# A change to a kernel

A Trainium2 kernel in Tile for eight cores. Each change is traced through the code before it is run; then its result is given, and at the end why.

## The inputs

From the reference program:

~~~python
D_MODEL = 1024
BATCH = 1
SEQ = 256
DEPTH = 1
DEC_BATCH = 1
DEC_SEQ = 512
PAST_LEN = 128
HEAD_DIM = 64
N_Q_HEADS = 8
N_KV_HEADS = 2
GQA_GROUP = N_Q_HEADS // N_KV_HEADS
ATTN_WIDTH = N_Q_HEADS * HEAD_DIM
KV_WIDTH = N_KV_HEADS * HEAD_DIM
WINDOW = 128
BLOCK = 128
ROPE_DIM = HEAD_DIM // 4
ROPE_THETA = 500000.0
HYENA_WIDTH = D_MODEL // 2
HYENA_ORDER = 2
SHORT_CONV = 3
FILTER_EMB = 33
FILTER_HIDDEN = 64
N_DIRS = 2
FILTER_OUT = N_DIRS * HYENA_ORDER * HYENA_WIDTH
DECAY_PCT_SHORT = 0.3
DECAY_PCT_LONG = 1.5
DECAY_TARGET = 1e-2
DECAY_SHIFT = 0.05
D_FF = 4 * D_MODEL
NORM_EPS = 1e-6
Q_END = ATTN_WIDTH
K_END = Q_END + KV_WIDTH
V_END = K_END + KV_WIDTH
HY_END = V_END + (HYENA_ORDER + 1) * HYENA_WIDTH
IN_PROJ_WIDTH = HY_END + 2 * D_MODEL
NEG_INF = -1e30
kernel_name = 'hybrid_swa_hyena_adaln_encoder'
~~~

The reference program's inputs, by name, type and shape, before any split over the cores:

~~~text
x_prompt: bfloat16 [1, 256, 1024]
x_sample: bfloat16 [1, 512, 1024]
c_prompt: bfloat16 [1, 1024]
c_sample: bfloat16 [1, 1024]
w_ada: bfloat16 [1, 1024, 6144]
b_ada: bfloat16 [1, 6144]
norm1_g: bfloat16 [1, 1024]
w_in: bfloat16 [1, 1024, 4352]
attn_sink: bfloat16 [1, 8]
conv_w: bfloat16 [1, 3, 1536]
conv_b: bfloat16 [1, 1536]
filt_w1: bfloat16 [1, 33, 64]
filt_b1: bfloat16 [1, 64]
filt_freq1: bfloat16 [1, 64]
filt_w2: bfloat16 [1, 64, 64]
filt_b2: bfloat16 [1, 64]
filt_freq2: bfloat16 [1, 64]
filt_w3: bfloat16 [1, 64, 2048]
hyena_bias: bfloat16 [1, 2, 512]
w_attn_o: bfloat16 [1, 512, 1024]
w_hyena_o: bfloat16 [1, 512, 1024]
w_out: bfloat16 [1, 1024, 1024]
norm2_g: bfloat16 [1, 1024]
w_up: bfloat16 [1, 1024, 4096]
w_down: bfloat16 [1, 4096, 1024]
w_ada_final: bfloat16 [1024, 2048]
b_ada_final: bfloat16 [2048]
final_g: bfloat16 [1024]
~~~

## The kernel

This version passes the check below.

~~~python
import math
from contextlib import ExitStack
import numpy as np
import ml_dtypes
from concourse import mybir, bass
from concourse.libnrt import PhysicalAddress, get_dma_mask_from_physical, logical_to_physical_core_id
FP = mybir.dt.float32
BF = mybir.dt.bfloat16
ACT = mybir.ActivationFunctionType
ALU = mybir.AluOpType
AX = mybir.AxisListType
ALLC = ("core_a", "core_b", "hbm")
G = [list(range(8))]
EPS = 1e-6
def bc(ap, dim, n):
    shp = list(ap.shape)
    shp[dim] = n
    return ap.broadcast_to(shp)
def input_shard_spec():
    return {
        "c_sample": (None, ALLC),
        "c_prompt": (None, ALLC),
        "w_ada": (None, ALLC, None),
        "w_ada_final": (ALLC, None),
        "w_up": (None, None, ALLC),
        "w_down": (None, ALLC, None),
    }
def _tables():
    bf = ml_dtypes.bfloat16
    perm = np.concatenate([np.arange(0, 512, 2), np.arange(1, 512, 2)])
    t = np.arange(512, dtype=np.float64)
    k = np.arange(512, dtype=np.float64) + 0.5
    ang = 2 * np.pi * np.outer(t, k) / 1024.0
    c, s = np.cos(ang), np.sin(ang)
    def part(a):
        return np.ascontiguousarray(a.reshape(4, 128, -1).transpose(1, 0, 2))
    fwd = np.stack([part(c[perm]), part(s[perm])], axis=1)
    inv = np.stack([part(c.T), part(s.T)], axis=1)
    def zfeat(L):
        tt = np.linspace(0.0, 1.0, L, dtype=np.float32)[:, None]
        w = (2.0 * math.pi * np.arange(L, dtype=np.float32)[:, None] / L).astype(np.float32)
        fr = np.linspace(1e-4, 15, 16, dtype=np.float32)[None, :]
        return np.concatenate([tt, np.cos(fr * w), -np.sin(fr * w)], axis=-1), tt
    z5, t5 = zfeat(512)
    z2, t2 = zfeat(256)
    z = np.concatenate([z5[perm], z2], 0).T.astype(np.float32)
    zh = z.astype(bf)
    z = np.concatenate([zh, (z - zh.astype(np.float32)).astype(bf)], 0)
    tt = np.concatenate([t5[perm], t2], 0)
    mx, mn = math.log(1e-2) / 0.3, math.log(1e-2) / 1.5
    deltas = np.abs(np.linspace(mn, mx, 512, dtype=np.float32))
    dec = np.exp(-tt * deltas[None, :]) + 0.05
    dec = dec.reshape(6, 128, 8, 64).transpose(1, 2, 0, 3)
    inv_freq = 500000.0 ** (-np.arange(8, dtype=np.float32) * 2.0 / 16)
    pos = np.concatenate([np.arange(512), np.arange(256)]).astype(np.float32)
    a = inv_freq[:, None] * pos[None, :]
    rope = np.stack([np.concatenate([np.cos(a), np.cos(a)], 0),
                     np.concatenate([-np.sin(a), np.sin(a)], 0)], 1)
    ident = np.eye(128, dtype=np.float32)
    qi = np.arange(128)[:, None]
    kj = np.arange(128)[None, :]
    mprev = np.where(kj >= qi, 0.0, -1e30)
    mnext = np.where(kj <= qi, 0.0, -1e30)
    swap = np.zeros((128, 128), np.float32)
    for b in (0, 64):
        for i in range(16):
            swap[b + (i + 8) % 16, b + i] = 1.0
    misc = np.concatenate([ident, mprev, mnext, swap], 1)
    return dict(fwd=fwd.astype(bf), inv=inv.astype(bf), z=z, dec=np.ascontiguousarray(dec).astype(bf),
                rope=rope.astype(bf), misc=misc.astype(bf))
def kernel(tc, ins, outs):
    nc = tc.nc
    T = _tables()
    d_fwd = nc.inline_tensor(T["fwd"], name="k_fwd")
    d_inv = nc.inline_tensor(T["inv"], name="k_inv")
    d_z = nc.inline_tensor(T["z"], name="k_z")
    d_dec = nc.inline_tensor(T["dec"], name="k_dec")
    d_rope = nc.inline_tensor(T["rope"], name="k_rope")
    d_misc = nc.inline_tensor(T["misc"], name="k_misc")
    V, A, P, PE, S = nc.vector, nc.scalar, nc.gpsimd, nc.tensor, nc.sync
    SEQ = ((0, 0, 512), (1, 512, 256))
    def after(inst, other):
        tc.add_manual_dep(inst.ins, other.ins.name, mybir.DependencyInfo(mybir.DependencyClass.Sync, mybir.DependencyReason.DATA))
    ET = mybir.EngineType
    with ExitStack() as top, ExitStack() as stack:
        top.enter_context(tc.manual_schedule(engines={ET.PE, ET.DVE, ET.Activation, ET.Pool, ET.SP}))
        sb = top.enter_context(tc.sbuf_pool(name="sb", bufs=1))
        wk = top.enter_context(tc.sbuf_pool(name="wk", bufs=2))
        pool1 = stack.enter_context(tc.sbuf_pool(name="ph1", bufs=1))
        px = stack.enter_context(tc.psum_pool(name="px", bufs=3))
        pt = stack.enter_context(tc.psum_pool(name="pt", bufs=2))
        pa_ = stack.enter_context(tc.psum_pool(name="pat", bufs=3))
        def st(shape, dt, name):
            return sb.tile(shape, dt, name=name)
        def s1(shape, dt, name):
            return pool1.tile(shape, dt, name=name)
        cT = st([128, 2], BF, "cT")
        wada = pool1.tile([128, 2048], BF, name="wada", tag="wa")
        xw = pool1.tile([128, 6, 1024], BF, name="xw", tag="xw")
        xin = [xw[:, i] for i in range(6)]
        misc = st([128, 512], BF, "misc")
        ident, mprev, mnext, swap = (misc[:, 128 * i:128 * i + 128] for i in range(4))
        vrow, vrow2 = st([64, 128], BF, "vrow"), st([32, 128], BF, "vrow2")
        zt = s1([66, 768], BF, "zt")
        fw1 = st([66, 64], BF, "fw1")
        fvec = st([64, 4], BF, "fvec")
        fw2 = st([64, 64], BF, "fw2")
        fw3 = st([64, 4, 64], BF, "fw3")
        dec = s1([128, 6, 64], BF, "dec")
        cvr = st([4, 3, 64], BF, "cvr")
        cbr = st([128, 3, 64], BF, "cbr")
        fwdT = s1([128, 2, 4, 512], BF, "fwdT")
        invT = s1([128, 2, 4, 512], BF, "invT")
        hbias = st([128, 2, 64], BF, "hbias")
        wA = s1([128, 8, 128], BF, "wA")
        wB = s1([128, 8, 128], BF, "wB")
        wC = s1([128, 8, 128], BF, "wC")
        wG = s1([128, 8, 256], BF, "wG")
        rope = s1([128, 2, 768], BF, "rope")
        sink = st([128, 1], BF, "sink")
        x96 = st([96, 1024], BF, "x96")
        wo = st([128, 8, 1024], BF, "wo")
        wout = st([128, 8, 1024], BF, "wout")
        def xload(i, E):
            src = ins["x_sample"][0][128 * i:128 * i + 128] if i < 4 else ins["x_prompt"][0][128 * (i - 4):128 * (i - 3)]
            return E.dma_start(out=xin[i], in_=src)
        S.dma_start(out=cT[:, 0:1], in_=ins["c_sample"].rearrange("o p -> p o"))
        xload(0, A)
        S.dma_start(out=cT[:, 1:2], in_=ins["c_prompt"].rearrange("o p -> p o"))
        xload(1, A)
        S.dma_start(out=misc[:], in_=d_misc[:, :])
        for i, nme in enumerate(["filt_b1", "filt_freq1", "filt_b2", "filt_freq2"]):
            P.dma_start(out=fvec[:, i:i + 1], in_=ins[nme].rearrange("o p -> p o"))
        xload(2, S)
        for r in (0, 33):
            P.dma_start(out=fw1[r:r + 33], in_=ins["filt_w1"][0])
        S.dma_start(out=wada[:], in_=ins["w_ada"][0][:, 0:2048])
        xload(3, S)
        S.dma_start(out=zt[:], in_=d_z[:, :])
        P.dma_start(out=vrow[0:48, :], in_=ins["b_ada"].rearrange("o (g p) -> (o g) p", p=128))
        P.dma_start(out=vrow[48:56, :], in_=ins["norm1_g"].rearrange("o (g p) -> (o g) p", p=128))
        pid = S.partition_id()
        kvh = S.snap(pid // 4)
        win = ins["w_in"][0].rearrange("(k p) n -> p k n", p=128)
        HY = 768
        gated = S.dma_start(out=wA[:, :, 0:64], in_=win[:, :, bass.ds(pid * 64 + HY, 64)])
        S.dma_start(out=wA[:, :, 64:128], in_=win[:, :, bass.ds(pid * 64 + HY + 1024, 64)])
        S.dma_start(out=fw2[:], in_=ins["filt_w2"][0])
        S.dma_start(out=wC[:, :, 0:64], in_=win[:, :, bass.ds(kvh * 64 + 640, 64)])
        S.dma_start(out=wC[:, :, 64:128], in_=win[:, :, bass.ds(pid * 64 + HY + 512, 64)])
        xload(4, S)
        xload(5, S)
        cw3 = ins["conv_w"][0].rearrange("t (g c) -> t g c", g=3)
        cb3 = ins["conv_b"].rearrange("o (g c) -> o g c", g=3)
        S.dma_start(out=cvr[0:3], in_=cw3[:, :, bass.ds(pid * 64, 64)])
        S.dma_start(out=cvr[3:4], in_=cb3[:, :, bass.ds(pid * 64, 64)])
        S.dma_start(out=fw3[:], in_=ins["filt_w3"][0].rearrange("h (g c) -> h g c", g=4)[:, :, bass.ds(pid * 64, 64)])
        S.dma_start(out=dec[:], in_=d_dec[:, bass.ds(pid, 1), :, :].rearrange("p o j c -> p (o j) c"))
        S.dma_start(out=wB[:, :, 0:64], in_=win[:, :, bass.ds(pid * 64, 64)])
        S.dma_start(out=wB[:, :, 64:128], in_=win[:, :, bass.ds(kvh * 64 + 512, 64)])
        S.dma_start(out=cbr[:], in_=bc(cb3[:, :, bass.ds(pid * 64, 64)], 0, 128))
        S.dma_start(out=hbias[:], in_=bc(ins["hyena_bias"][:, :, bass.ds(pid * 64, 64)], 0, 128))
        S.dma_start(out=fwdT[:, 1], in_=d_fwd[:, 1])
        S.dma_start(out=fwdT[:, 0], in_=d_fwd[:, 0])
        P.memset(rope[:, 0], 1.0)
        P.memset(rope[:, 1], 0.0)
        S.dma_start(out=rope[0:16], in_=d_rope[:, :, :])
        S.dma_start(out=rope[64:80], in_=d_rope[:, :, :])
        S.dma_start(out=sink[:], in_=bc(ins["attn_sink"][:, bass.ds(pid, 1)], 0, 128))
        S.dma_start(out=invT[:, 0], in_=d_inv[:, 0])
        S.dma_start(out=invT[:, 1], in_=d_inv[:, 1])
        S.dma_start(out=wG[:], in_=win[:, :, bass.ds(pid * 256 + 2304, 256)])
        S.dma_start(out=vrow2[0:8, :], in_=ins["norm2_g"].rearrange("o (g p) -> (o g) p", p=128))
        S.dma_start(out=vrow2[8:16, :], in_=ins["final_g"].rearrange("(g p) -> g p", p=128))
        S.dma_start(out=vrow2[16:32, :], in_=ins["b_ada_final"].rearrange("(g p) -> g p", p=128))
        epst = st([128, 1], FP, "epst")
        V.memset(epst[:], EPS)
        mhalf = st([128, 1], FP, "mhalf")
        V.memset(mhalf[:], -0.5)
        ones = st([128, 128], BF, "ones")
        V.memset(ones[:], 1.0)
        uA = s1([128, 772], BF, "uA")
        uC = s1([128, 772], BF, "uC")
        for u in (uA, uC):
            V.memset(u[:, 0:1], 0.0)
            V.memset(u[:, 513:515], 0.0)
            V.memset(u[:, 771:772], 0.0)
        warm = st([128, 1], FP, "warm")
        A.activation(warm[:], epst[:], ACT.Silu)
        m1a = st([128, 8, 32], FP, "m1a")
        m2a = s1([128, 8, 96], FP, "m2a")
        GT = st([128, 8, 2, 96], BF, "GT")
        AH = st([128, 8, 96], BF, "AH")
        cc = stack.enter_context(tc.collective(replica_groups=G, shared_outs=[m1a[:], m2a[:], GT[:], AH[:]], sems=5))
        sems = list(cc.sems)
        def send(cc, sem, dst, src, **kw):
            inc = cc.remote_dma_broadcast_einops(dst, src, remote_sem=sem, **kw)
            cc.wait_inc(sem, inc, acquire=[dst])
        AG = dict(repeat="R p f -> S p R f")
        A2A = dict(rearrange="R p S c -> S p R c")
        cs = st([128, 2], BF, "cs")
        def mods_send(w, n, al, sem, E):
            ps = pt.tile([128, n, 2], FP, name="mp", tag="t")
            for j in range(n):
                PE.matmul(ps[:, j], w[:, 128 * j:128 * j + 128], cs[:], start=True, stop=True)
            mine = st([128, 2 * n], FP, al.name + "m")
            cp = (V.tensor_copy if E is V else A.copy)(mine[:], ps[:].rearrange("p n c -> p (n c)"))
            send(cc, sem, al[:], mine[:], **AG)
            return cp
        def mods_sum(n, al):
            res = st([128, n, 2], FP, al.name + "s")
            V.tensor_reduce(res[:].rearrange("p n c -> p (n c)"), al[:].rearrange("p r f -> p f r"), AX.X, ALU.add)
            return res
        def bc2(ap):
            return bc(ap.unsqueeze(2), 2, 2)
        ssq = [st([128, 1], FP, f"ssq{i}") for i in range(6)]
        rs1 = [st([128, 1], FP, f"rs1{i}") for i in range(6)]
        xp = {}
        ssqh = st([128, 1], FP, "ssqh")
        def square(i, E, sl=slice(0, 1024), acc=None):
            sqj = wk.tile([128, 1024], BF, name="sqj", tag="sqj", bufs=2)
            acc = ssq[i] if acc is None else acc
            if E is V:
                V.scalar_tensor_tensor(sqj[:, sl], xin[i][:, sl], 1.0, xin[i][:, sl], ALU.mult, ALU.mult, accum_out=acc[:])
            else:
                A.activation(sqj[:, sl], xin[i][:, sl], ACT.Square, accum_out=acc[:])
        def scale_a(i):
            V.tensor_scalar(ssq[i][:], ssq[i][:], 1.0 / 1024, EPS, ALU.mult, ALU.add)
            P.tensor_tensor(rs1[i][:], ssq[i][:], mhalf[:], ALU.pow)
        def scale_b(i):
            V.tensor_scalar(xin[i], xin[i], rs1[i][:], None, ALU.mult)
        def flip(i):
            for k in range(8):
                o = xp[k // 2][:, k % 2, 128 * i:128 * i + 128] if i < 4 else xp[4 + k // 4][:, k % 4, 128 * (i - 4):128 * (i - 3)]
                PE.transpose(o, xin[i][:, 128 * k:128 * k + 128], ident)
        h = s1([128, 8, 768], BF, "h")
        def modulate(sq, k, E):
            t0, n = SEQ[sq][1:]
            src = xp[k // 2][:, k % 2, :] if sq == 0 else xp[4 + k // 4][:, k % 4, :]
            if E is V:
                V.tensor_scalar(h[:, k, t0:t0 + n], src, a1[:, k, sq:sq + 1], m1[:, k, sq:sq + 1], ALU.mult, ALU.add)
            else:
                A.activation(h[:, k, t0:t0 + n], src, ACT.Identity, scale=a1[:, k, sq:sq + 1], bias=m1[:, k, sq:sq + 1])
        MAGIC = 12582912.0
        HV = (slice(0, 384), slice(384, 768))
        fu = s1([64, 768], FP, "fu")
        fr = s1([64, 768], FP, "fr")
        def fpre(pairs):
            res = []
            for sl in HV:
                ps = pa_.tile([64, 384], FP, name="fp", tag="a")
                for i, (lhs, rhs) in enumerate(pairs):
                    PE.matmul(ps[:], lhs, rhs[:, sl], start=(i == 0), stop=(i == len(pairs) - 1))
                res.append(ps)
            return res
        def farg(ps, bi):
            for sl, p in zip(HV, ps):
                A.activation(fu[:, sl], p[:], ACT.Identity, scale=fs[:, bi + 1:bi + 2], bias=fb[:, bi:bi + 1])
        def fred(hv=HV, E=V):
            for sl in hv:
                E.tensor_scalar(fr[:, sl], fu[:, sl], MAGIC, MAGIC, ALU.add, ALU.subtract)
                E.tensor_tensor(fu[:, sl], fu[:, sl], fr[:, sl], ALU.subtract)
        def fsin(o, hv=HV):
            for sl in hv:
                A.activation(o[:, sl], fu[:, sl], ACT.Sin, scale=2 * math.pi * (1 - 2e-7))
        def proj(w, sq, order=range(8), late=False):
            t0, n = SEQ[sq][1:]
            ps = (pa_ if late else pt).tile([128, 512], FP, name="pj", tag="a" if late else "t")
            for i, k in enumerate(order):
                PE.matmul(ps[:, 0:n], w[:, k], h[:, k, t0:t0 + n], start=(i == 0), stop=(i == 7))
            return ps[:, 0:n]
        A.activation(cs[:], cT[:], ACT.Silu)
        square(0, A)
        square(1, V)
        scale_a(0)
        scale_a(1)
        square(2, A)
        hot = pt.tile([128, 512], FP, name="hot", tag="t")
        for b in range(4):
            xp[b] = (px if b < 3 else pa_).tile([128, 2, 512], BF, name="xpa", tag="x" if b < 3 else "a")
        for _ in range(6):
            PE.matmul(hot[:], ident, misc[:], start=True, stop=True)
        scale_b(0)
        scale_a(2)
        scale_b(1)
        cp = mods_send(wada, 16, m1a, sems[0], V)
        after(gated, cp)
        flip(0)
        flip(1)
        fvf = st([64, 4], FP, "fvf")
        V.tensor_copy(fvf[:], fvec[:])
        fs = st([64, 4], FP, "fs")
        V.tensor_scalar(fs[:], fvf[:], 1.0 / (2 * math.pi), None, ALU.mult)
        fb = st([64, 4], FP, "fb")
        V.tensor_tensor(fb[:, 0:3], fvf[:, 0:3], fs[:, 1:4], ALU.mult)
        square(3, A, slice(0, 512))
        square(3, V, slice(512, 1024), ssqh)
        scale_b(2)
        f1 = fpre([(fw1[:], zt)])
        flip(2)
        V.tensor_tensor(ssq[3][:], ssq[3][:], ssqh[:], ALU.add)
        scale_a(3)
        farg(f1, 0)
        vp = pt.tile([128, 56], BF, name="vp", tag="t")
        PE.transpose(vp[:], vrow[0:56, :], ident[0:56, 0:56])
        vec = st([128, 88], FP, "vec")
        m1 = mods_sum(16, m1a)
        scale_b(3)
        V.tensor_copy(vec[:, 0:56], vp[:])
        flip(3)
        h1 = s1([64, 768], FP, "fh1")
        fred(HV[:1], P)
        V.tensor_tensor(m1[:], m1[:], bc2(vec[:, 0:16]), ALU.add)
        a1 = st([128, 8, 2], FP, "a1")
        V.scalar_tensor_tensor(a1[:], m1[:, 8:16], 1.0, bc2(vec[:, 48:56]), ALU.add, ALU.mult)
        h1h = s1([64, 768], BF, "h1h")
        h1l = s1([64, 768], BF, "h1l")
        KO = (2, 0, 3, 1, 4, 5, 6, 7)
        for k in KO:
            modulate(0, k, A if k in (0, 1, 6) else V)
        pA0 = proj(wA, 0, KO)
        cvp = pa_.tile([128, 8], BF, name="cvp", tag="a")
        PE.transpose(cvp[0:64, 0:4], cvr[:, 0, :], ident[0:4, 0:4])
        PE.transpose(cvp[64:128, 0:4], cvr[:, 2, :], ident[0:4, 0:4])
        PE.transpose(cvp[:, 4:8], cvr[:, 0:2, :].rearrange("t g c -> t (g c)"), ident[0:4, 0:4])
        pC0 = proj(wC, 0)
        square(5, A)
        fred(HV[1:], V)
        square(4, V)
        scale_a(4)
        scale_a(5)
        cv = st([128, 8], FP, "cv")
        V.tensor_copy(cv[:], cvp[:])
        w3pm = s1([64, 2, 128], BF, "w3pm")
        f3 = fw3[:].rearrange("h (d o) c -> h d (o c)", d=2)
        V.tensor_tensor(w3pm[:, 0], f3[:, 0], f3[:, 1], ALU.add)
        V.tensor_tensor(w3pm[:, 1], f3[:, 0], f3[:, 1], ALU.subtract)
        for hv in HV:
            fsin(h1, (hv,))
            fsin(h1h, (hv,))
            V.tensor_tensor(h1l[:, hv], h1[:, hv], h1h[:, hv], ALU.subtract)
        A.copy(uA[:, 1:513], pA0)
        scale_b(4)
        scale_b(5)
        f2 = fpre([(fw2[:], h1h), (fw2[:], h1l)])
        A.copy(uC[:, 1:513], pC0)
        farg(f2, 2)
        for b in range(2):
            xp[4 + b] = px.tile([128, 4, 256], BF, name="xpb", tag="x")
        flip(4)
        flip(5)
        dg = s1([128, 3, 128], BF, "dg")
        for i in range(3):
            V.tensor_scalar(dg[:, i], ident, cv[:, i:i + 1], None, ALU.mult)
        fred()
        h2f = s1([64, 768], BF, "fh2")
        KP = (0, 4, 1, 5, 2, 6, 3, 7)
        for k in KP:
            modulate(1, k, V if k > 3 else A)
        fsin(h2f)
        pB0 = proj(wB, 0)
        uB = s1([128, 768], BF, "uB")
        A.copy(uB[:, 0:512], pB0)
        A.activation(warm[0:64], h2f[:, 0:1], ACT.Exp)
        ah = st([128, 8, 96], BF, "ah")
        cC = s1([128, 770], BF, "cC")
        pr = slice(64, 128)
        def conv_c(a, n):
            d = cC[pr, a:a + n]
            A.activation(d, uC[pr, a + 1:a + 1 + n], ACT.Identity, scale=cv[pr, 5:6], bias=cv[pr, 7:8])
            V.scalar_tensor_tensor(d, uC[pr, a:a + n], cv[pr, 4:5], d, ALU.mult, ALU.add)
            V.scalar_tensor_tensor(d, uC[pr, a + 2:a + 2 + n], cv[pr, 6:7], d, ALU.mult, ALU.add)
        taps = pool1.tile([128, 6, 256], BF, name="taps", tag="wa")
        def tap(j2):
            ps = pa_.tile([128, 2, 256], FP, name="tp", tag="a")
            for jj in range(2):
                j = 2 * j2 + jj
                PE.matmul(ps[:, jj], h2f[:, 128 * j:128 * j + 128], w3pm[:].rearrange("h a b -> h (a b)"), start=True, stop=True)
            V.tensor_tensor(taps[:, 2 * j2:2 * j2 + 2].rearrange("p j (g c) -> p j g c", c=64),
                            ps[:].rearrange("p j (g c) -> p j g c", c=64),
                            bc(dec[:, 2 * j2:2 * j2 + 2].unsqueeze(2), 2, 4), ALU.mult)
        xv = s1([128, 6, 128], BF, "xv")
        def conv_mm(js):
            xvp = px.tile([128, 4, 128], FP, name="xvp", tag="x")
            a, b_ = js[0], js[-1] + 1
            for j in js:
                for i in range(3):
                    b = 256 * (j % 2) + j // 2 + i if j < 4 else 514 + 128 * (j - 4) + i
                    src = uA[:, b:b + 256 - j // 2:2] if j < 4 else uA[:, b:b + 128]
                    PE.matmul(xvp[:, j - a], src, dg[:, i], start=(i == 0), stop=(i == 2))
            V.tensor_tensor(xv[:, a:b_].rearrange("p j (g c) -> p j g c", g=2), xvp[:, 0:b_ - a].rearrange("p j (g c) -> p j g c", g=2),
                            bc(cbr[:, 0:3:2, :].unsqueeze(1), 1, b_ - a), ALU.add)
        hb = [wk.tile([128, 128], FP, name="hb", tag="hb") for _ in range(2)]
        for i, N in enumerate((1024, 512)):
            V.tensor_scalar(hb[i][:], hbias[:].rearrange("p o c -> p (o c)"), 2.0 / N, None, ALU.mult)
        for j2 in range(3):
            tap(j2)
        conv_mm(range(4))
        pA1 = proj(wA, 1, KP)
        A.copy(uA[:, 515:771], pA1)
        conv_c(0, 512)
        pC1 = proj(wC, 1)
        A.copy(uC[:, 515:771], pC1)
        pB1 = proj(wB, 1)
        A.copy(uB[:, 512:768], pB1)
        sink_f = st([128, 1], FP, "sinkf")
        nsink = st([128, 1], FP, "nsink")
        V.tensor_copy(sink_f[:], sink[:])
        V.tensor_scalar(nsink[:], sink_f[:], -1.0, None, ALU.mult)
        O = [st([96, 7, 512], BF, f"O{i}") for i in range(2)]
        for o in O:
            P.memset(o[:], 0.0)
        wad2 = pool1.tile([128, 6144], BF, name="wad2", tag="xw")
        S.dma_start(out=wad2[:, 0:2048], in_=ins["w_ada"][0][:, 2048:4096])
        S.dma_start(out=wad2[:, 2048:4096], in_=ins["w_ada"][0][:, 4096:6144])
        S.dma_start(out=wad2[:, 4096:6144], in_=ins["w_ada_final"][:, :])
        S.dma_start(out=wo[0:64], in_=ins["w_attn_o"][0].rearrange("(r p) n -> p r n", p=64))
        S.dma_start(out=wo[64:128], in_=ins["w_hyena_o"][0].rearrange("(r p) n -> p r n", p=64))
        S.dma_start(out=x96[0:64, :], in_=ins["x_sample"][0][bass.ds(pid * 64, 64), :])
        S.dma_start(out=x96[64:96, :], in_=ins["x_prompt"][0][bass.ds(pid * 32, 32), :])
        wout_l = []
        for i in range(2):
            wout_l.append(S.dma_start(out=wout[:, 4 * i:4 * i + 4], in_=ins["w_out"][0][512 * i:512 * i + 512].rearrange("(k p) n -> p k n", p=128)))
        spec = s1([128, 2, 6, 128], BF, "spec")
        def spectra(s0, nj, nk, j0, k0, N):
            for cs_ in (1, 0):
                ps = px.tile([128, 512], FP, name="sp", tag="x")
                for kc in range(nk):
                    for j in range(nj):
                        PE.matmul(ps[:, 128 * kc:128 * kc + 128], fwdT[:, cs_, j, 128 * kc:128 * kc + 128],
                                  taps[:, j0 + j, 128 * cs_:128 * cs_ + 128], start=(j == 0), stop=(j == nj - 1))
                src = ps[:, 0:128 * nk].rearrange("p (k c) -> p k c", c=128)
                if cs_:
                    A.activation(spec[:, 1, k0:k0 + nk], src, ACT.Copy, scale=2.0 / N)
                else:
                    V.scalar_tensor_tensor(spec[:, 0, k0:k0 + nk], src, 2.0 / N, bc(hb[s0][:].unsqueeze(1), 1, nk), ALU.mult, ALU.add)
        def forward(rhs):
            U = []
            for c_ in range(2):
                u = px.tile([128, 6, 64], FP, name="U", tag="x")
                for kc in range(6):
                    nj, j0, kk = (4, 0, kc) if kc < 4 else (2, 4, kc - 4)
                    for j in range(nj):
                        PE.matmul(u[:, kc], fwdT[:, c_, j, 128 * kk:128 * kk + 128], rhs(j0 + j),
                                  start=(j == 0), stop=(j == nj - 1))
                U.append(u)
            return U
        def multiply(U, o):
            t1 = wk.tile([128, 2, 6, 64], BF, name="t1", tag="t1")
            t2 = wk.tile([128, 2, 6, 64], BF, name="t2", tag="t2")
            Y = wk.tile([128, 2, 6, 64], BF, name="Y", tag="Y")
            for c_ in range(2):
                V.tensor_tensor(t1[:, c_], U[c_][:], spec[:, 0, :, 64 * o:64 * o + 64], ALU.mult)
                V.tensor_tensor(t2[:, c_], U[c_][:], spec[:, 1, :, 64 * o:64 * o + 64], ALU.mult)
            V.tensor_tensor(Y[:, 0], t1[:, 0], t2[:, 1], ALU.subtract)
            V.tensor_tensor(Y[:, 1], t1[:, 1], t2[:, 0], ALU.add)
            return Y
        qT = s1([64, 768], BF, "qT")
        kT = s1([64, 768], BF, "kT")
        swt = s1([128, 768], BF, "swt")
        def swap_mm(sq):
            t0, n = SEQ[sq][1:]
            sw = pt.tile([128, 512], FP, name="sw", tag="t")
            PE.matmul(sw[:, 0:n], swap, uB[:, t0:t0 + n], start=True, stop=True)
            return sw[:, 0:n]
        def rotate(sq, sw):
            t0, n = SEQ[sq][1:]
            sl = slice(t0, t0 + n)
            V.tensor_tensor(swt[:, sl], sw, rope[:, 1, sl], ALU.mult)
            V.tensor_tensor(uB[:, sl], uB[:, sl], rope[:, 0, sl], ALU.mult)
            V.tensor_tensor(qT[:, sl], uB[0:64, sl], swt[0:64, sl], ALU.add)
            V.tensor_tensor(kT[:, sl], uB[64:128, sl], swt[64:128, sl], ALU.add)
        att = {}
        def blocks_of(i):
            lo, hi = (0, 4) if i < 4 else (4, 6)
            return [b for b in (i - 1, i, i + 1) if lo <= b < hi]
        def att_m(i):
            bl = blocks_of(i)
            sc = pa_.tile([128, 512], FP, name="sc", tag="a")
            first = True
            for bi, b in enumerate(bl):
                if b != i:
                    PE.matmul(sc[:, 128 * bi:128 * bi + 128], ident, mprev if b < i else mnext, start=first, stop=False)
                    first = False
            att[i] = sc
        def att_a(i):
            bl = blocks_of(i)
            w = 128 * len(bl)
            sc = att[i]
            for bi, b in enumerate(bl):
                PE.matmul(sc[:, 128 * bi:128 * bi + 128], qT[:, 128 * i:128 * i + 128], kT[:, 128 * b:128 * b + 128],
                          start=False, stop=(bi == len(bl) - 1))
            mx = wk.tile([128, 1], FP, name="mx", tag="mx", bufs=4)
            V.tensor_reduce(mx[:], sc[:, 0:w], AX.X, ALU.max)
            nm = wk.tile([128, 1], FP, name="nm", tag="nm", bufs=4)
            V.tensor_scalar(nm[:], mx[:], -0.125, nsink[:], ALU.mult, ALU.min)
            e = wk.tile([128, 384], BF, name="e", tag="e", bufs=4)
            esum = wk.tile([128, 1], FP, name="esum", tag="esum", bufs=4)
            A.activation(e[:, 0:w], sc[:, 0:w], ACT.Exp, bias=nm[:], scale=0.125, accum_out=esum[:])
            es = wk.tile([128, 1], FP, name="es", tag="es", bufs=4)
            A.activation(es[:], nm[:], ACT.Exp, bias=sink_f[:])
            att[i] = (sc, e, es, esum, bl, w)
        def att_b(i):
            sc, e, es, esum, bl, w = att[i]
            V.tensor_tensor(es[:], es[:], esum[:], ALU.add)
            V.reciprocal(es[:], es[:])
            V.tensor_scalar(e[:, 0:w], e[:, 0:w], es[:], None, ALU.mult)
        def att_c(i):
            sc, e, es, esum, bl, w = att[i]
            ep = sc[:].bitcast(BF)[:, 0:384]
            for bi in range(len(bl)):
                PE.transpose(ep[:, 128 * bi:128 * bi + 128], e[:, 128 * bi:128 * bi + 128], ident)
            eT = wk.tile([128, 384], BF, name="eT", tag="eT", bufs=4)
            A.copy(eT[:, 0:w], ep[:, 0:w])
            att[i] += (eT,)
        def att_d(i):
            sc, e, es, esum, bl, w, eT = att[i]
            oc = sc[0:64, 384:512]
            for bi, b in enumerate(bl):
                PE.matmul(oc, vT[:, b], eT[:, 128 * bi:128 * bi + 128], start=(bi == 0), stop=(bi == len(bl) - 1))
            if i < 4:
                A.copy(ah[0:64, 2 * i:2 * i + 2, 0:64], oc.rearrange("p (s c) -> p s c", c=64))
            else:
                A.copy(ah[0:64, 4 * (i - 4):4 * (i - 3), 64:96], oc.rearrange("p (s c) -> p s c", c=32))
        gt = [wk.tile([128, 8, 96], BF, name="g", tag="g") for _ in range(2)]
        def gate(q, sq):
            gate_act(q, sq, proj(wG[:, :, 128 * q:128 * q + 128], sq, late=(q, sq) == (1, 0)))
        def gate_act(q, sq, ps):
            CSq = (slice(0, 64), slice(64, 96))[sq]
            A.activation(gt[q][:, :, CSq], ps.rearrange("p (s c) -> p s c", s=8), ACT.Tanh, scale=0.5)
        def gate_send(q):
            ts = V.tensor_scalar(gt[q][:], gt[q][:], 0.5, 0.5, ALU.mult, ALU.add)
            send(cc, sems[3 + q], GT[:, :, q], gt[q][:], **A2A)
            return ts
        vT = s1([128, 6, 64], BF, "vT")
        def flip_v(js):
            vtp = pa_.tile([128, 4, 64], BF, name="vtp", tag="a")
            for i, j in enumerate(js):
                b = 1 + 128 * j if j < 4 else 515 + 128 * (j - 4)
                PE.transpose(vtp[:, i], uC[0:64, b:b + 128], ident[0:64, 0:64])
            A.copy(vT[:, js[0]:js[-1] + 1], vtp[:, 0:len(js)])
        flip_v(range(4))
        sw0 = swap_mm(0)
        flip_v(range(4, 6))
        rotate(0, sw0)
        spectra(0, 4, 4, 0, 0, 1024)
        conv_mm(range(4, 6))
        conv_c(514, 256)
        sw1 = swap_mm(1)
        rotate(1, sw1)
        spectra(1, 2, 2, 4, 4, 512)
        vp2 = pt.tile([128, 32], BF, name="vp2", tag="t")
        PE.transpose(vp2[:], vrow2[:], ident[0:32, 0:32])
        U0 = forward(lambda j: xv[:, j, 64:128])
        Y0 = multiply(U0, 0)
        V.tensor_copy(vec[:, 56:88], vp2[:])
        for i in range(3):
            att_m(i)
        for i in range(3):
            att_a(i)
        gate(0, 1)
        yp = px.tile([128, 6, 64], FP, name="yp", tag="x")
        for j in range(6):
            cols = slice(256 * (j % 2) + (j // 2 if j < 4 else 0), 256 * (j % 2) + 256, 2)
            ks = [(c_, kc) for kc in range(4 if j < 4 else 2) for c_ in range(2)]
            for i, (c_, kc) in enumerate(ks):
                PE.matmul(yp[:, j], invT[:, c_, kc, cols], Y0[:, c_, kc if j < 4 else kc + 4], start=(i == 0), stop=(i == len(ks) - 1))
        z1 = s1([128, 6, 64], BF, "z1")
        V.tensor_tensor(z1[:], yp[:], xv[:, :, 0:64], ALU.mult)
        cp2 = mods_send(wad2, 48, m2a, sems[1], A)
        after(wout_l[1], cp2)
        att_b(0)
        att_b(1)
        att_b(2)
        U1 = forward(lambda j: z1[:, j])
        Y1 = multiply(U1, 1)
        att_c(0)
        att_c(1)
        att_c(2)
        att_d(0)
        att_d(1)
        att_d(2)
        for i in range(3, 6):
            att_m(i)
        for i in range(3, 6):
            att_a(i)
        zp = [px.tile([128, 512], FP, name="zp", tag="x") for _ in range(2)]
        for i in range(8):
            PE.matmul(zp[0][64:128, :], Y1[:, i % 2, i // 2], invT[:, i % 2, i // 2, :], start=(i == 0), stop=(i == 7))
        for i in range(4):
            PE.matmul(zp[1][64:128, 0:256], Y1[:, i % 2, 4 + i // 2], invT[:, i % 2, i // 2, 0:512:2], start=(i == 0), stop=(i == 3))
        att_b(3)
        att_b(4)
        att_b(5)
        g11 = proj(wG[:, :, 128:256], 1)
        att_c(3)
        att_c(4)
        att_c(5)
        gate_act(1, 1, g11)
        V.tensor_tensor(ah[64:128, :, 0:64], zp[0][64:128, :].rearrange("p (s c) -> p s c", c=64),
                        cC[64:128, 0:512].rearrange("p (s c) -> p s c", c=64), ALU.mult)
        V.tensor_tensor(ah[64:128, :, 64:96], zp[1][64:128, 0:256].rearrange("p (s c) -> p s c", c=32),
                        cC[64:128, 514:770].rearrange("p (s c) -> p s c", c=32), ALU.mult)
        m2 = mods_sum(48, m2a)
        V.tensor_tensor(m2[:, 0:32], m2[:, 0:32], bc2(vec[:, 16:48]), ALU.add)
        V.tensor_tensor(m2[:, 32:48], m2[:, 32:48], bc2(vec[:, 72:88]), ALU.add)
        for o, gcol in ((16, 56), (40, 64)):
            V.tensor_scalar(m2[:, o:o + 8], m2[:, o:o + 8], 1.0, None, ALU.add)
            V.tensor_tensor(m2[:, o:o + 8], m2[:, o:o + 8], bc2(vec[:, gcol:gcol + 8]), ALU.mult)
        m2b = st([128, 48, 2], BF, "m2b")
        V.tensor_copy(m2b[:], m2[:])
        mga = st([128, 8, 2], FP, "mga")
        V.tensor_tensor(mga[:], m2[:, 0:8], m2[:, 16:24], ALU.mult)
        mk = st([2, 4], FP, "mk")
        V.tensor_scalar(mk[:, 0:2], ident[0:2, 0:2], 1.0 / 1024, None, ALU.mult)
        V.tensor_scalar(mk[:, 2:4], ident[0:2, 0:2], EPS, None, ALU.mult)
        def table(src, name):
            t = st([128, 8, 96], FP, name)
            A.copy(t[:, :, 0:64], bc(src[:, :, 0:1], 2, 64))
            A.copy(t[:, :, 64:96], bc(src[:, :, 1:2], 2, 32))
            return t
        g00 = proj(wG[:, :, 0:128], 0)
        att_d(3)
        att_d(4)
        att_d(5)
        gate_act(0, 0, g00)
        send(cc, sems[2], AH[:], ah[:], **A2A)
        gate_send(0)
        xrp = pa_.tile([128, 8, 96], BF, name="xrp", tag="a")
        for k in range(8):
            PE.transpose(xrp[:, k], x96[:, 128 * k:128 * k + 128], ident[0:96, 0:96])
        xT = st([128, 8, 96], FP, "xT")
        gate(1, 0)
        V.tensor_copy(xT[:], xrp[:])
        gl = gate_send(1)
        A.activation(warm[0:64], gt[1][0:64, 0, 95:96], ACT.Sqrt)
        tA2 = table(m2[:, 16:24], "tA2")
        tGA = table(mga, "tGA")
        brow = st([2, 512], BF, "brow")
        shrow = st([2, 1024], BF, "shrow")
        bcol = st([128, 4, 2], BF, "bcol")
        stack.close()
        pool3 = stack.enter_context(tc.sbuf_pool(name="ph3", bufs=1, reuse_waits="tile"))
        p4 = stack.enter_context(tc.psum_pool(name="p4", bufs=4))
        p2 = stack.enter_context(tc.psum_pool(name="p2", bufs=2))
        pq = stack.enter_context(tc.psum_pool(name="pq", bufs=2))
        def s3(shape, dt, name):
            return pool3.tile(shape, dt, name=name)
        wup = s3([128, 8, 512], BF, "wup")
        wup_l = S.dma_start(out=wup[:], in_=ins["w_up"][0].rearrange("(k p) n -> p k n", p=128))
        after(wup_l, gl)
        wdn = s3([128, 4, 1024], BF, "wdn")
        wdn_l = S.dma_start(out=wdn[:], in_=ins["w_down"][0].rearrange("(k p) n -> p k n", p=128))
        H2 = [s3([128, 8, n, 96], BF, f"H2{i}") for i, n in enumerate((1, 1, 2, 2, 2))]
        HK = ((0, 0), (1, 0), (2, 0), (2, 1), (3, 0), (3, 1), (4, 0), (4, 1))
        stdA = s3([2, 8, 96], BF, "stdA")
        Ds = [s3([128, 8, 2, 64], BF, f"Ds{i}") for i in range(4)]
        Dp = [s3([128, 8, n, 32], BF, f"Dp{n}") for n in (5, 3)]
        shared = H2 + [stdA] + Ds + Dp + O
        cc = stack.enter_context(tc.collective(replica_groups=G, shared_outs=[t[:] for t in shared], sems=16))
        sems = list(cc.sems)
        def rows(dst, cols):
            rp = pq.tile([2, 512], FP, name="rp", tag="q")
            for m in range(4):
                PE.matmul(rp[:, 128 * m:128 * m + 128], cols(m), ident, start=True, stop=True)
            A.copy(dst, rp[:])
        GTv = GT[:].rearrange("p r q c -> p (r q) c")
        mgb = []
        for hf in range(2):
            pa = p4.tile([128, 4, 96], FP, name="pa", tag="s")
            ph = p4.tile([128, 4, 96], FP, name="ph", tag="s")
            for mm in range(4):
                m = 4 * hf + mm
                for r in range(8):
                    for ps, p0 in ((pa, 0), (ph, 64)):
                        PE.matmul(ps[:, mm], wo[p0:p0 + 64, r, 128 * m:128 * m + 128], AH[p0:p0 + 64, r], start=(r == 0), stop=(r == 7))
            mg = s3([128, 4, 96], BF, f"mg{hf}")
            mg2 = s3([128, 4, 96], BF, f"mh{hf}")
            mb = s3([128, 4, 96], BF, f"mb{hf}")
            V.tensor_tensor(mg[:], pa[:], GTv[:, 4 * hf:4 * hf + 4], ALU.mult)
            V.tensor_tensor(mg2[:], ph[:], GTv[:, 8 + 4 * hf:12 + 4 * hf], ALU.mult)
            V.tensor_tensor(mb[:], mg[:], mg2[:], ALU.add)
            mgb.append(mb)
        XA = st([128, 8, 96], FP, "XA")
        V.tensor_tensor(XA[:], xT[:], tA2[:], ALU.mult)
        tG1 = table(m2[:, 0:8], "tG1")
        for hf in range(2):
            rows(shrow[:, 512 * hf:512 * hf + 512], lambda m: m2b[:, 32 + 4 * hf + m])
        po = [p2.tile([128, 2, 96], FP, name="po", tag="p") for _ in range(2)]
        po += [p4.tile([128, 2, 96], FP, name="po", tag="s") for _ in range(2)]
        for m in range(8):
            for k in range(4):
                PE.matmul(po[m // 2][:, m % 2], wout[:, k, 128 * m:128 * m + 128], mgb[0][:, k], start=(k == 0 and m % 2 == 0), stop=False)
        x2 = s3([128, 8, 96], FP, "x2")
        pos = s3([128, 8, 96], FP, "pos")
        for c in range(4):
            for m in (2 * c, 2 * c + 1):
                for k in range(4, 8):
                    PE.matmul(po[c][:, m % 2], wout[:, k, 128 * m:128 * m + 128], mgb[1][:, k - 4], start=False, stop=(k == 7 and m % 2 == 1))
            sl = slice(2 * c, 2 * c + 2)
            ga = wk.tile([128, 2, 96], FP, name="ga", tag="ga")
            V.tensor_tensor(ga[:], po[c][:], tGA[:, sl], ALU.mult)
            A.copy(pos[:, sl], po[c][:])
            xa = s3([128, 2, 96], BF, f"xa{c}")
            if c == 0:
                for i in range(2):
                    V.tensor_tensor(xa[:, i], ga[:, i], XA[:, i], ALU.add)
                    send(cc, sems[i], H2[i][:, :, 0], xa[:, i], **AG)
            else:
                last = V.tensor_tensor(xa[:], ga[:], XA[:, sl], ALU.add)
                send(cc, sems[c + 1], H2[c + 1][:].rearrange("p r k c -> p r (k c)"), xa[:].rearrange("p k c -> p (k c)"), **AG)
        bps = pq.tile([128, 4, 2], FP, name="bps", tag="q")
        for m in range(4):
            for k in range(8):
                PE.matmul(bps[:, m], wup[:, k, 128 * m:128 * m + 128], m2b[:, 8 + k], start=(k == 0), stop=(k == 7))
        V.tensor_copy(bcol[:], bps[:])
        after(wdn_l, last)
        sq2 = s3([128, 8, 96], BF, "sq2")
        for sl in (slice(0, 4), slice(4, 8)):
            V.tensor_tensor(x2[:, sl], pos[:, sl], tG1[:, sl], ALU.mult)
            V.tensor_tensor(x2[:, sl], x2[:, sl], xT[:, sl], ALU.add)
            A.activation(sq2[:, sl], x2[:, sl], ACT.Square)
        dgF = s3([128, 8, 2, 128], BF, "dgF")
        for m in range(8):
            P.tensor_tensor(dgF[:, m], bc(ident.unsqueeze(1), 1, 2), bc(m2[:, 40 + m].unsqueeze(2), 2, 128), ALU.mult)
        us = [p4.tile([128, 512], FP, name="us", tag="s") for _ in range(4)]
        up = [p2.tile([128, 2, 256], FP, name="upp", tag="p") for _ in range(2)]
        def up_mm(k, m, sq, stop=False):
            h_, o = HK[k]
            w = wup[:, k, 128 * m:128 * m + 128]
            if sq == 0:
                PE.matmul(us[m][:], w, H2[h_][:, :, o, 0:64], start=(k == 0), stop=stop)
            else:
                PE.matmul(up[m // 2][:, m % 2], w, H2[h_][:, :, o, 64:96], start=(k == 0 and m % 2 == 0), stop=stop)
        def up_step(k):
            for m in range(4):
                for sq in range(2):
                    up_mm(k, m, sq)
        for k in range(3):
            up_step(k)
        ss = pq.tile([128, 96], FP, name="ss", tag="q")
        for k in range(8):
            PE.matmul(ss[:], ones[:], sq2[:, k], start=(k == 0), stop=(k == 7))
        CS = (slice(0, 64), slice(64, 96))
        std = s3([2, 96], BF, "std")
        for sq in range(2):
            A.activation(std[:, CS[sq]], ss[0:2, CS[sq]], ACT.Sqrt, scale=mk[:, sq:sq + 1], bias=mk[:, 2 + sq:3 + sq])
        send(cc, sems[5], stdA[:], std[:], **AG)
        r2 = s3([128, 96], FP, "r2")
        V.tensor_scalar(r2[:], ss[:], 1.0 / 1024, EPS, ALU.mult, ALU.add)
        V.tensor_tensor(x2[:], x2[:], bc(r2[:].unsqueeze(1), 1, 8), ALU.mult)
        x2b = s3([128, 8, 96], BF, "x2b")
        V.tensor_copy(x2b[:], x2[:])
        ed = s3([1, 96], BF, "ed")
        V.scalar_tensor_tensor(ed[:], r2[0:1], 1024.0 * EPS, r2[0:1], ALU.mult, ALU.mult)
        up_step(3)
        rows(brow[:], lambda m: bcol[:, m])
        for k in range(4, 6):
            up_step(k)
        for sq in range(2):
            for m in range(4):
                o = us[m][:] if sq == 0 else up[m // 2][:, m % 2]
                PE.matmul(o, brow[:, 128 * m:128 * m + 128], stdA[:, :, CS[sq]], start=False, stop=False)
        up_step(6)
        act = s3([128, 4, 768], BF, "act")
        ra = [s3([128, 512], BF, f"ra{m}") for m in range(6)]
        for m in range(4):
            up_mm(7, m, 0, True)
            if m:
                A.activation(ra[m][:], us[m][:], ACT.Relu)
            else:
                V.tensor_scalar(ra[m][:], us[m][:], 0.0, None, ALU.max)
            V.tensor_tensor(act[:, m, 0:512], ra[m][:], ra[m][:], ALU.mult)
        for m in range(4):
            up_mm(7, m, 1, m % 2 == 1)
        for j in range(2):
            A.activation(ra[4 + j][:].rearrange("p (a c) -> p a c", a=2), up[j][:], ACT.Relu)
            r_ = ra[4 + j][:].rearrange("p (a c) -> p a c", a=2)
            V.tensor_tensor(act[:, 2 * j:2 * j + 2, 512:768], r_, r_, ALU.mult)
        xf = s3([128, 8, 96], BF, "xf")
        NT = (64, 32)
        PM = (0, 5, 8)
        def span(sq, c):
            return (2 * c, 2 * c + 2) if sq == 0 else PM[c:c + 2]
        def down(sq, c, D, sem, then={}):
            t0, n, nt = SEQ[sq][1], SEQ[sq][2], NT[sq]
            lo, hi = span(sq, c)
            dm = pool3.tile([128, 8, hi - lo, nt], BF, name=f"dm{sq}{c}", tag=f"dm{hi - lo}", bufs=4 if sq == 0 else 1)
            for m in range(lo, hi):
                mm = m - lo
                if sq == 0:
                    ps = p4.tile([128, 512], FP, name="dn", tag="s")
                else:
                    ps = p4.tile([128, 256], FP, name="dnp", tag="s")
                for k in (0, 1, 2, 3):
                    PE.matmul(ps[:], wdn[:, k, 128 * m:128 * m + 128], act[:, k, t0:t0 + n], start=(k == 0), stop=(k == 3))
                A.activation(dm[:, :, mm], ps[:].rearrange("p (s c) -> p s c", c=nt), ACT.Copy, scale=m2[:, 24 + m, sq:sq + 1])
                for f in then.get(m, ()):
                    f()
            send(cc, sem, D[:].rearrange("p r m c -> p r (m c)"), dm[:].rearrange("p s m c -> p s (m c)"), **A2A)
        sq3 = {0: [], 1: []}
        qsum = {}
        def total(sq, c, D):
            nt, cs_ = NT[sq], CS[sq]
            lo, hi = span(sq, c)
            sl, nm = slice(lo, hi), hi - lo
            q = s3([128, nm, nt], BF, f"q{sq}{c}")
            if sq == 0:
                s = s3([128, nm, nt], FP, f"s{sq}{c}")
                V.tensor_reduce(s[:], D[:].rearrange("p r m c -> p m c r"), AX.X, ALU.add)
                V.tensor_tensor(s[:], s[:], x2[:, sl, cs_], ALU.add)
                src = s[:]
            else:
                sp = p2.tile([128, nm, nt], FP, name="sp", tag="p")
                PE.matmul(sp[:], ident, x2b[:, sl, cs_], start=True, stop=False)
                for r in range(8):
                    PE.matmul(sp[:], ident, D[:, r], start=False, stop=(r == 7))
                src = sp[:]
            if sq == 0 and c < 3:
                V.tensor_copy(xf[:, sl, cs_], src)
                P.tensor_tensor(q[:], src, src, ALU.mult)
                if c:
                    P.tensor_tensor(q[:], q[:], qsum[0], ALU.add)
                qsum[0] = q[:]
            elif sq == 0:
                V.tensor_tensor(q[:], src, src, ALU.mult)
                V.tensor_copy(xf[:, sl, cs_], src)
            else:
                A.activation(q[:], src, ACT.Square)
                V.tensor_copy(xf[:, sl, cs_], src)
            if sq or c > 1:
                for mm in range(nm):
                    sq3[sq].append(q[:, mm])
        def sums(sq, js, n):
            for j in js:
                PE.matmul(fss[sq], sq3[sq][j], ones[:, 0:1], start=(j == 0), stop=(j == n - 1))
                PE.matmul(fst[sq], ones[:, 0:NT[sq]], sq3[sq][j], start=(j == 0), stop=(j == n - 1))
                if j == 0:
                    PE.matmul(fss[sq], ed[:, CS[sq]], ones[0:1, 0:1], start=False, stop=False)
                    PE.matmul(fst[sq], ones[0:1, 0:NT[sq]], ed[:, CS[sq]], start=False, stop=False)
        yo = s3([96, 1024], BF, "yo")
        r3 = s3([96, 1], FP, "r3")
        def to_first(sq, late):
            pr = CS[sq]
            for arm in tc.SwitchCoreId([ET.Pool], n=256):
                rank = arm.logical % 8
                phys = [logical_to_physical_core_id(arm.logical - rank + r, arm.node_id_4) for r in range(8)]
                masks = [get_dma_mask_from_physical(p, phys[0]) for p in phys]
                pa = PhysicalAddress.from_phys(phys[0])
                if rank:
                    for i in range(2):
                        cc.remote_dma(O[i][pr, rank - 1], yo[pr, 512 * i:512 * i + 512], remote_sem=sems[12 + 2 * sq + i],
                                      pid=pa.pnc, routing_id=pa.rid, dma_engine_mask=masks[rank])
                else:
                    for q in late:
                        for i in range(2):
                            cc.wait_inc(sems[12 + 2 * q + i], sum(bin(m).count("1") for m in masks[1:]), acquire=[O[i][CS[q]]])
        yts = {}
        def turn(sq, ms):
            pr, cs_ = CS[sq], CS[sq]
            for m in ms:
                if m % 4 == 0:
                    yts[sq, m // 4] = p4.tile([96, 512], FP, name="yt", tag="s")
                yt = yts[sq, m // 4]
                PE.matmul(yt[pr, 128 * (m % 4):128 * (m % 4) + 128], xf[:, m, cs_], dgF[:, m, sq], start=(m % 4 == 0), stop=False)
        srs = {}
        def roots(sq):
            nt, pr = NT[sq], CS[sq]
            srs[sq] = s3([2, nt], BF, f"sr{sq}")
            A.activation(srs[sq][:], fst[sq][0:2], ACT.Sqrt, scale=mk[:, sq:sq + 1])
            A.activation(r3[pr], fss[sq], ACT.Sqrt, scale=1.0 / 1024)
            V.reciprocal(r3[pr], r3[pr])
        def finish(sq):
            nt, cs_ = NT[sq], CS[sq]
            pr = CS[sq]
            sr = srs[sq]
            for hf in range(2):
                PE.matmul(yts[sq, hf][pr], sr[:], shrow[:, 512 * hf:512 * hf + 512], start=False, stop=True)
            A.activation(yo[pr, 0:512], yts[sq, 0][pr], ACT.Copy, scale=r3[pr])
            V.tensor_scalar(yo[pr, 512:1024], yts[sq, 1][pr], r3[pr], None, ALU.mult)
        def store(sq, out):
            pr, nt = CS[sq], NT[sq]
            ov = out[0].rearrange("(r j) n -> j r n", j=nt)
            S.dma_start(out=out[0][0:nt], in_=yo[pr])
            for i in range(2):
                S.dma_start(out=ov[:, 1:8, 512 * i:512 * i + 512], in_=O[i][pr])
        fs_ = [pq.tile([128, 512], FP, name="fss", tag="q") for _ in range(2)]
        fss = [fs_[0][0:64, 0:1], fs_[1][64:96, 0:1]]
        fst = [fs_[1][0:64, 64:128], fs_[0][0:32, 64:96]]
        for c in range(4):
            down(0, c, Ds[c], sems[6 + c])
        for c in range(3):
            total(0, c, Ds[c])
        down(1, 0, Dp[0], sems[10])
        total(0, 3, Ds[3])
        down(1, 1, Dp[1], sems[11])
        sums(0, range(4), 4)
        roots(0)
        turn(0, range(8))
        finish(0)
        to_first(0, (0,))
        total(1, 0, Dp[0])
        total(1, 1, Dp[1])
        sums(1, range(5), 8)
        turn(1, range(5))
        sums(1, range(5, 8), 8)
        roots(1)
        turn(1, range(5, 8))
        finish(1)
        to_first(1, (1,))
        with tc.If(pid == 0):
            store(0, outs[1])
            store(1, outs[0])
~~~

## The check

Each version is built for the chip and then run in the instruction-level simulator with its race detector on. The run must end, and the outputs must be finite and agree with the reference within bounds. A version can fail by a data race, a semaphore race, a deadlock, NaN or inf, wrong values, a read of memory that it has not written, or a refusal by the build. The simulator fills memory that was never written with NaN and refuses most reads of bytes that still belong to an earlier tile. Tile gives a tile its slot at its first write; tiles of one tag take their slots in the order in which the code first writes them, while other ready work may be reordered; a deadlock over slots is found when the kernel is built.

## Change 1, to the kernel above

~~~diff
--- before.py
+++ after.py
@@ -263,12 +263,13 @@
         def fsin(o, hv=HV):
             for sl in hv:
                 A.activation(o[:, sl], fu[:, sl], ACT.Sin, scale=2 * math.pi * (1 - 2e-7))
-        def proj(w, sq, order=range(8), late=False):
+        def proj(w, sq, order=range(8), ps=None, late=False):
             t0, n = SEQ[sq][1:]
-            ps = (pa_ if late else pt).tile([128, 512], FP, name="pj", tag="a" if late else "t")
-            for i, k in enumerate(order):
-                PE.matmul(ps[:, 0:n], w[:, k], h[:, k, t0:t0 + n], start=(i == 0), stop=(i == 7))
-            return ps[:, 0:n]
+            if ps is None:
+                ps = (pa_ if late else pt).tile([128, 512], FP, name="pj", tag="a" if late else "t")[:, 0:n]
+            for k in order:
+                PE.matmul(ps, w[:, k], h[:, k, t0:t0 + n], start=(k == order[0] and order[0] == 0), stop=(k == order[-1] and order[-1] == 7))
+            return ps
         A.activation(cs[:], cT[:], ACT.Silu)
         square(0, A)
         square(1, V)
@@ -559,6 +560,7 @@
         for i in range(3):
             att_a(i)
         gate(0, 1)
+        gate(1, 1)
         yp = px.tile([128, 6, 64], FP, name="yp", tag="x")
         for j in range(6):
             cols = slice(256 * (j % 2) + (j // 2 if j < 4 else 0), 256 * (j % 2) + 256, 2)
@@ -592,11 +594,10 @@
         att_b(3)
         att_b(4)
         att_b(5)
-        g11 = proj(wG[:, :, 128:256], 1)
+        g00 = proj(wG[:, :, 0:128], 0, range(4))
         att_c(3)
         att_c(4)
         att_c(5)
-        gate_act(1, 1, g11)
         V.tensor_tensor(ah[64:128, :, 0:64], zp[0][64:128, :].rearrange("p (s c) -> p s c", c=64),
                         cC[64:128, 0:512].rearrange("p (s c) -> p s c", c=64), ALU.mult)
         V.tensor_tensor(ah[64:128, :, 64:96], zp[1][64:128, 0:256].rearrange("p (s c) -> p s c", c=32),
@@ -619,7 +620,7 @@
             A.copy(t[:, :, 0:64], bc(src[:, :, 0:1], 2, 64))
             A.copy(t[:, :, 64:96], bc(src[:, :, 1:2], 2, 32))
             return t
-        g00 = proj(wG[:, :, 0:128], 0)
+        proj(wG[:, :, 0:128], 0, range(4, 8), g00)
         att_d(3)
         att_d(4)
         att_d(5)
~~~

### Trace

1. The diff, hunk by hunk.
 - `proj` gains a parameter `ps=None` ahead of `late`. It draws its tile from `pt` tag "t" or `pa_` tag "a" only when none is given. The flags become `start=(k == order[0] and order[0] == 0)` and `stop=(k == order[-1] and order[-1] == 7)`. This touches the banks of every `proj` caller.
 - `gate(1, 1)` is added after `gate(0, 1)`: one more "t" tile, and a write of `gt[1][:, :, 64:96]`.
 - `g11` and its later `gate_act(1, 1, g11)` go. `g00 = proj(wG[:, :, 0:128], 0, range(4))` takes their place.
 - The full `g00` projection becomes `proj(wG[:, :, 0:128], 0, range(4, 8), g00)`.

2. Call forms. Is any positional argument shifted by the new parameter? The calls are `proj(wA, 0, KO)`, `proj(wA, 1, KP)`, `proj(wC, 0)` and similar, `late=(q, sq) == (1, 0)` by keyword, and the split pair. `late` is never positional, so none is shifted. `range(4)[0]` and `range(8)[-1]` are legal on ranges and tuples. `ps` is now a `[:, 0:n]` view, as the matmul output and the return value were before.

3. The split `g00`. For `range(4)`, k=0 gives start True, k=1..3 give start False, and at k=3 stop needs `order[-1] == 7`, which is False. For `range(4, 8)`, k=4 equals order[0], but order[0] is 4, so start is False; at k=7 stop is True. The eight matmuls form one group over 512 fp32 columns, which is one full bank. Can another group clear that bank's bits in between? Between the halves come `att_c(3..5)`, vector work and tables. `att_c` writes into `att[i][0]`, a `pa_` tile. No "t" tile is first written there, and two live tiles never share a bank. The sum survives.

4. "t" slots around the moved work. The order is `vp2`, gate(0,1) pj, gate(1,1) pj, the `mp` of `mods_send(wad2, ...)`, then `g00`. With two slots, gate(1,1) can use the slot of `vp2`, which `V.tensor_copy(vec[:, 56:88], vp2[:])` has read earlier in the code. `mp` follows gate(0,1), read by its tanh, and `g00` follows gate(1,1), read by its own. No reader of an older tile depends on a newer one, so no cycle appears. After that, gate(1,0) uses `pa_`, as it did.

5. `gt[1]`. Both `g` tiles have two slots, and gate(1,1) writes columns 64:96 while gate(1,0) writes 0:64 before `gate_send(1)`. `wG` and `h` are complete by then: `modulate(1, k, ...)` stands long before. No wait belonging to a foreign buffer went with the removed `g11`.

6. The callers with the default order. `range(8)`: k=0 gives start True, k=7 gives stop True, the middle trips neither. This is the same as before for `wB`, `wC` and `wG`.

7. `KP = (0, 4, 1, 5, 2, 6, 3, 7)`. order[0] is 0, so the first trip starts; the last is 7, so it stops. This is unchanged.

8. `KO = (2, 0, 3, 1, 4, 5, 6, 7)`, used in `pA0 = proj(wA, 0, KO)`. First trip k=2: `k == order[0]` is True, `order[0] == 0` is False, so start is False. Second trip k=0: `k == order[0]` is False, so start is False. Every later trip also gives False. At k=7 stop is True. The old code gave `start=(i == 0)`, True at k=2. `ps` is None here, so this is a fresh "t" tile, and no earlier matmul has opened a group in it. The group has no start at all.

9. Does that matter, or are the bits clear? The Trainium skill's PSUM page states that a matmul without the first flag adds where the bit is set and overwrites where it is clear, and that only TensorE changes the bits. So the history of the slot decides. The "t" tiles before `pA0` are, in order of first write: `hot` (512 columns, six matmuls with start True), the `mp` of `mods_send(wada, 16, ...)`, then `vp` (a bf16 transpose).

10. Taking two slots in turn: `hot` in slot 0, `mp` in slot 1, `vp` in slot 0, `pA0` in slot 1. In slot 1 `mp` ran `PE.matmul(ps[:, j], ..., start=True, stop=True)` for j=0..15. Each start clears the whole bank and sets two columns: j=0 sets 0 and 1, j=7 sets 14 and 15, j=15 sets 30 and 31. The last leaves columns 30 and 31 set and the rest clear. The first `pA0` matmul, k=2, therefore overwrites columns 0..29 and 32..511, and at 30 and 31 reads back what `mp` left and adds to it.

11. Could another slot choice rescue it? If `pA0` followed `hot` directly, all 512 bits would be set and the whole bank would carry old sums. If it followed `vp`, the transpose has cleared the bank, and the same skill page reports that a bf16 transpose leaves its own outputs' bits unset, so on a chip the matmul would overwrite and the result would be right. The slot picker's code is not printed. With slots taken in turn, `mp` is the predecessor.

12. Form of the failure. At columns 30 and 31 the accumulate is a read of bytes that still hold `mp`, a released tile, before `pA0` has written them. The check refuses such reads. If the accumulate were not counted as a read and no other check refused it, finite stale modulation sums would enter `uA` at two sample tokens and pass into the convolution, giving wrong values whose size the printed lines do not fix. NaN is unlikely, since `mp` holds finite sums.

13. Weighing. The split `g00` and the moved `gate(1, 1)` close. The fault is the `KO` projection, which lost its start flag, and it is met early, at the first `proj`. Forecast: a refused read of an earlier tile's PSUM data. Wrong values come second; a pass is unlikely.

Verdict before the run: it reads memory that it has not written, or goes out of bounds (chance of passing: 9 in 100).

### Result

The version read memory that it had not written, or went out of bounds.

~~~text
concourse.bass_interp.WorkerFailure: Worker process crashed during simulation: 1 (exit code 1), 2 (exit code 1), 3 (exit code 1), 4 (exit code 1), 5 (exit code 1), 6 (exit code 1), 7 (exit code 1)
Worker 1 raised RuntimeError: Attempt to read data for psum tensor pj_349 (id: 10) accessed memory that's potentially conflicting with
- mp_253 (line 203, id: 6)
(The other workers' errors are in this exception's `raised`, and on stderr.)
~~~

## Trying a fix

Steps 8, 10 and 12 found this: `pj_349` (id 10) is the tile of `proj(wA, 0, KO)`, whose first matmul, k=2, lacks the start flag, and `mp_253` (line 203, id 6) is the modulation tile that held the slot before. A fresh tile must start whatever its order.

~~~diff
--- before.py
+++ after.py
@@ -266,8 +266,9 @@
         def proj(w, sq, order=range(8), ps=None, late=False):
             t0, n = SEQ[sq][1:]
-            if ps is None:
+            fresh = ps is None
+            if fresh:
                 ps = (pa_ if late else pt).tile([128, 512], FP, name="pj", tag="a" if late else "t")[:, 0:n]
             for k in order:
-                PE.matmul(ps, w[:, k], h[:, k, t0:t0 + n], start=(k == order[0] and order[0] == 0), stop=(k == order[-1] and order[-1] == 7))
+                PE.matmul(ps, w[:, k], h[:, k, t0:t0 + n], start=(fresh and k == order[0]), stop=(k == order[-1] and order[-1] == 7))
             return ps
         A.activation(cs[:], cT[:], ACT.Silu)
~~~

Every projection that draws its own tile now starts on its first trip, so `KO` starts at k=2. The second half of `g00` receives a tile and still adds. Stop stays right, since every full order ends in 7. The remaining risk is a fault hidden behind this early one, in the moved `gate(1, 1)` or in the "t" tile that `g00` holds across `att_c`; both trace clean through the two slots, so a pass is expected. Chance of passing: 93 in 100.

The patched version passed the check.

The run confirms that the kernel with the restored start passes, with the split `g00` and the moved `gate(1, 1)` kept; no run tested either of those alone, and the patched version was not run on a chip. The patch cures the fault, adds no order and gives up nothing of the change. Another place to mend is `KO` itself, made to begin with 0, at the price of its order.

## Why change 1 failed

The rule comes from the Trainium skill's PSUM page: a matmul without the first flag adds where a bit is set and overwrites where it is clear. Before the change `start=(i == 0)` protected `pA0`, since it went by the position in the order and was true for the first entry whatever its k. By the same page a chip would silently add old modulation sums at two columns, so it would be harmed too (not run).

The trace in hindsight. The forecast was right. Step 8 decided it by running `KO` by hand, and steps 9 and 10 gave the predecessor and the surviving bits, which recount correctly. Step 3 has one slip: no table is filled between the halves of `g00`, because only `def table` stands there and its calls come after `gate_send(1)`; the conclusion of the step does not change. Step 11 left open which slot `pA0` takes, since the slot picker is not printed, and step 12 whether the accumulate counts as a read; the message settles both, for the slot of `mp` and for a read. The split `g00` and the moved `gate(1, 1)`, closed in steps 3 to 5, also stand in the patched version, which passed.

To carry over. When a matmul loop's start flag is rewritten to test the value of the index, run it for every order passed in, above all a permuted one, and check that each fresh PSUM tile gets a start on its first matmul, unless its region was first set to 0 for the matmuls to add onto.
